# A change to a kernel

A Trainium2 kernel in raw Bass. Each change is traced through the code before it is run; then its result is given, and at the end why.

## The inputs

From the reference program:

~~~python
D_MODEL = 2048
BATCH = 1
SEQ = 256
DEPTH = 1
CTX_LEN = 256
GRID_W = 64
ATTN_HEADS = 8
ATTN_HEAD_DIM = 64
ATTN_VALUE_DIM = 2 * ATTN_HEAD_DIM
ATTN_WIDTH = ATTN_HEADS * ATTN_VALUE_DIM
QK_WIDTH = 2 * ATTN_HEADS * ATTN_HEAD_DIM
ROPE_THETA = 10000.0
Q_BLOCK = 128
POOL_WINDOWS = (2, 4, 8, 16)
POOL_GROUPS = len(POOL_WINDOWS)
POOL_WIDTH = D_MODEL // 2
POOL_GROUP_DIM = POOL_WIDTH // POOL_GROUPS
N_BRANCHES = 2
D_FF = 4 * D_MODEL
EPS = 1e-6
Q_OFF = 0
K_OFF = Q_OFF + QK_WIDTH
V_OFF = K_OFF + QK_WIDTH
P_OFF = V_OFF + ATTN_WIDTH
G_OFF = P_OFF + POOL_WIDTH
IN_WIDTH = G_OFF + N_BRANCHES * D_MODEL
DEPTH_2 = 2
N_MIXERS = 3
HEAD_DIM = 64
ROPE_DIM = HEAD_DIM // 4
ROPE_THETA_2 = 500000.0
NORM_EPS = 1e-5
A_HEADS = D_MODEL // HEAD_DIM
A_KV_HEADS = A_HEADS // 8
A_GROUP = A_HEADS // A_KV_HEADS
A_WIDTH = A_HEADS * HEAD_DIM
A_KV_WIDTH = A_KV_HEADS * HEAD_DIM
A_IN = 2 * A_WIDTH + 2 * A_KV_WIDTH
A_WINDOW = 128
A_QBLOCK = 128
B_HEADS = D_MODEL // HEAD_DIM
def setup_inputs(seed=0):
    out = dict(first_inputs(seed))
    for name, value in second_inputs(seed + 1).items():
        if name != "x":
            out[name + "_2"] = value
    return out
def setup_inputs(seed=0):
    import zlib
    import numpy as np
    out = dict(_drawn_inputs(seed))
    spreads = {}
    factors = {'q_norm_w': 4.414,
     'k_norm_w': 3.638,
     'lambda_q1': 8.0,
     'lambda_q2': 3.935,
     'norm_w_2': 8.0,
     'final_norm_w_2': 2.784,
     'a_sinks_2': 8.0,
     'b_cmp_k_pos_2': 8.0,
     'b_cmp_k_w1_2': 3.632,
     'b_cmp_k_w2_2': 3.637,
     'b_cmp_v_pos_2': 6.603}
    for name, (base, spread) in spreads.items():
        noise = np.random.default_rng([zlib.crc32(name.encode()), seed]).standard_normal(out[name].shape)
        drawn = base * np.exp(spread * noise) if base else spread * noise
        out[name] = __import__('jax').numpy.asarray(drawn.astype(out[name].dtype))
    for name, factor in factors.items():
        out[name] = (out[name] * factor).astype(out[name].dtype)
    return out
~~~

## The kernel

This version passes the check below. Parts that the changes do not touch are left out, as marked.

~~~python
from contextlib import ExitStack
import concourse.bass as bass
import concourse.mybir as mybir
import numpy as np
F32, F32R, I32 = mybir.dt.float32, mybir.dt.float32r, mybir.dt.int32
ACT = mybir.ActivationFunctionType
ALU = mybir.AluOpType
AX = mybir.AxisListType
P = 128
D = 2048
KT = D // P
NW = 512
UK = 4
L = 256
T = L // P
HEADS1, VD = 8, 128
W1 = 1024
EPS1, EPS2 = 1e-6, 1e-5
LAM_INIT = 0.8 - 0.6
HD = 64
KVG = 4
# ... lines 22 to 29 left out
UNIT, GROUP = {}, {}
UNITS = _g = 0
for _name, _nu, _ng in PHASES:
    UNIT[_name], GROUP[_name] = UNITS, _g
# ... lines 34 to 53 stand in the diff
for _e in range(4):
    for _i in CONDITIONS_MLP:
        LOADED_BEHIND[UNIT["mlp"] + 16 * _e + _i] += ["sum"]
LOADS = CONDITIONS_FIRST * ["mod"]
for _u in range(UNITS):
# ... lines 59 to 64 left out
BUILD = {}
_b = 0
# ... lines 67 to 73 stand in the diff
OUT_ORDER = [(0, 0), (0, 1), (0, 2), (1, 0), (1, 1), (1, 2), (0, 3), (1, 3)] + [(n, k) for n in (2, 3) for k in range(4)]
OUT_DONE = {6: 0, 7: 1, 11: 2, 15: 3}
# ... lines 76 to 82 stand in the diff
         12: ("turn", "b_ks"), 13: ("norm", 1), 14: ("turn", "b_kw"), 15: ("turn", "b_q2")}
def plus(base, step, i):
    return base if i is None else base + step * i
def dit_kernel(nc, a, out):
    ctx = ExitStack()
    sb = lambda n, s, d=F32: ctx.enter_context(nc.sbuf_tensor(n, s, d))
    sem = lambda n: ctx.enter_context(nc.semaphore(n))
    v3 = lambda ap, n: ap.rearrange("p (t n) -> p t n", n=n)
    raw = sb("raw", [P, 4, UK, NW])
    whi = sb("whi", [P, 2, UK, NW], F32R)
    wlo = sb("wlo", [P, 2, UK, NW], F32R)
    xhi = sb("xhi", [P, KT, L], F32R)
    xlo = sb("xlo", [P, KT, L], F32R)
    with nc.sbuf_tensor("hhi", [P, 8, L], F32R) as hhi, nc.sbuf_tensor("hlo", [P, 8, L], F32R) as hlo:
        pass
    qkv = sb("qkv", [P, 10240])
    with nc.sbuf_tensor("front", [P, 8192], F32), nc.sbuf_tensor("ghi", [P, KT, L], F32R) as ghi, \
            nc.sbuf_tensor("glo", [P, KT, L], F32R) as glo:
        pass
    with nc.sbuf_tensor("front2", [P, 12288], F32), nc.sbuf_tensor("chi", [P, 4, L], F32R) as chi, \
            nc.sbuf_tensor("clo", [P, 4, L], F32R) as clo:
        pass
    arena = sb("arena", [P, 16384])
    res, rows, big = arena[:, 0:4096], arena[:, 4096:8192], arena[:, 8192:16384]
    res3, rows3 = v3(res, D), v3(rows, D)
    ident = sb("ident", [P, P])
    cols1 = sb("cols1", [P, P])
    cols2 = sb("cols2", [P, V_END])
    modcol = sb("modcol", [P, 64])
# ... lines 112 to 116 left out
    mean, rstd, neghalf = sb("mean", [P, 12]), sb("rstd", [P, 12]), sb("neghalf", [P, 12])
    lam = sb("lam", [P, 8])
    m8, s8 = sb("m8", [P, 2, 8]), sb("s8", [P, 2, 8])
# ... lines 120 to 124 left out
    vec1, vec2 = big[:, 2048:2176], big[:, 2176:2304]
    lamv = v3(big[:, 2304:2560], HD)
    qkw = v3(big[:, 2560:2688], HD)
    qkws = v3(big[:, 2688:2816], HD)
    rcos, rsin = v3(big[:, 2816:3200], HD), v3(big[:, 3200:3584], HD)
    posf, ang, angk, invf = (v3(big[:, 3584 + 16 * n:3600 + 16 * n], ROT) for n in range(4))
# ... lines 131 to 136 stand in the diff
    front_out = {("q", 0): qk6[:, 0:2], ("k", 0): qk6[:, 2:4], ("k", 1): qk6[:, 4:6], ("v", 0): v1[:, 0:2], ("v", 1): v1[:, 2:4],
                 ("u", 0): u_rows}
    gates = v3(big, 2 * D)
# ... lines 140 to 142 left out
    band = rows[:, 2048:4096].rearrange("p (s g n) -> p s g n", s=2, g=4)
    poolw = big[:, 6144:8192].rearrange("p (g c n) -> p g c n", g=4, c=2)
    cosw, sinw = v3(tab[:, 0:384], HD), v3(tab[:, 384:768], HD)
# ... lines 146 to 155 stand in the diff
    cond_sum, ones = qkv[:, 4096:6144], sel[:, 0:P]
    mix_tile = lambda kt: 2 * (kt // 4) + kt % 2 + 8 * (kt % 4 // 2)
# ... lines 158 to 204 left out
    acc = ctx.enter_context(nc.psum_tensor("acc", [P, 4, NW], F32))
    turn = ctx.enter_context(nc.psum_tensor("turn", [P, 2, NW], F32))
    aux = ctx.enter_context(nc.psum_tensor("aux", [P, 2, NW], F32))
# ... lines 208 to 210 left out
    hi_ready, lo_ready = sem("hi_ready"), sem("lo_ready")
    units_used, cond_used, shared_done = sem("units_used"), sem("cond_used"), sem("shared_done")
    acc_freed = sem("acc_freed")
    turned = sem("turned")
    hi_rounded, xt_ready = sem("hi_rounded"), sem("xt_ready")
    act_chain, dve_chain = sem("act_chain"), sem("dve_chain")
    params_in, setup_turned, cols_ready = sem("params_in"), sem("setup_turned"), sem("cols_ready")
    silu_exp, modw_ready = sem("silu_exp"), sem("modw_ready")
    sumsq_ready, mean_ready, rstd_ready = sem("sumsq_ready"), sem("mean_ready"), sem("rstd_ready")
# ... lines 220 to 225 stand in the diff
    slab_ready, slab_turned, slabT_ready = sem("slab_ready"), sem("slab_turned"), sem("slabT_ready")
    scores1, max1, exp1, attn1 = sem("scores1"), sem("max1"), sem("exp1"), sem("attn1")
    attn_turned, attnT_ready, head_out, head_done = sem("attn_turned"), sem("attnT_ready"), sem("head_out"), sem("head_done")
    head_sq = sem("head_sq")
    cond_summed, norm_columns, norm_taken = sem("cond_summed"), sem("norm_columns"), sem("norm_taken")
    y_done, y_ready, head_turned, headT_ready, up_hi, up_ready = (sem(n) for n in (
        "y_done", "y_ready", "head_turned", "headT_ready", "up_hi", "up_ready"))
    first_rows_done, first_rows_added = sem("first_rows_done"), sem("first_rows_added")
    x_in = [sem(f"x_in{n}") for n in range(4)]
# ... lines 235 to 252 left out
        b, rows = FRONT_PRODUCTS[p % 12]
# ... lines 254 to 256 left out
        (quarter, n) = divmod(p, 12)
        b, rows = FRONT_PRODUCTS[n]
        if FRONT[b][0] in "kv" and rows == 0:
# ... lines 260 to 279 left out
    def _(sp):
        count = {"load": 0, "plain": 0, "mod": 0, "sum": 0}
        def load(kind, src, narrow=False):
# ... lines 283 to 303 left out
        def load_unit(src, narrow=False):
# ... lines 305 to 313 left out
                for k in range(4):
                    load_unit(w[k * 512:(k + 1) * 512, c0 + j * NW:c0 + (j + 1) * NW])
# ... lines 316 to 327 stand in the diff
        for j in range(4):
            for k in range(4):
# ... lines 330 to 351 left out
        for t, half, through, n in ((0, 0, final_act, 1), (0, 1, final_act, 2), (1, 0, final_dve, 1), (1, 1, final_act, 3)):
            cols = slice(half * W1, (half + 1) * W1)
            sp.wait_ge(through, n)
            sp.dma_start(out[t * P:(t + 1) * P, cols], rows3[:, t, cols]).then_inc(out_sent, 16)
        sp.wait_ge(out_sent, 64)
# ... lines 357 to 365 stand in the diff
            (vec2[V_NORM_A:V_POOL, :], a["norm_w"].rearrange("l (r n) -> (l r) n", n=P)),
            (vec2[V_POOL:V_SUBLN, :], a["pool_scale"].rearrange("(r n) -> r n", n=P)),
# ... lines 368 to 382 stand in the diff
            pool.tensor_tensor(rstd_o, mean_o, neghalf[:, 0:1], ALU.pow).then_inc(rstd_ready, 1)
        def root(n, width, i=None, per=0, first=0):
# ... lines 385 to 391 stand in the diff
        pool.dma_start(poolw, a["pool_w"].rearrange("g (c p) n -> p g c n", p=P)).then_inc(pool_in, 16)
        root(RMS["att1"], 12)
# ... lines 394 to 402 left out
        for n in range(4):
            cols = slice(n * NW, (n + 1) * NW)
# ... lines 405 to 414 left out
        at = ATTN["a"]
# ... lines 416 to 442 left out
    def _(act):
# ... lines 444 to 446 left out
        def split_halves(first, n, i=None, per=0, loads=0):
            loads = loads or per
            for k, half in ((h // 2, h % 2) for h in range(first, first + n)):
                if k < UNITS:
                    n = LOAD_OF_UNIT[k]
                    if half == 0:
                        act.wait_ge(raw_in[n % 4], plus(16 * (n // 4 + 1), 4 * loads, i))
                    if k >= 2:
                        act.wait_ge(units_used, plus(2 * k - 3 + half, 2 * per, i))
                    on = slice(half * UK // 2, (half + 1) * UK // 2)
                    act.activation(whi[:, k % 2, on], raw[:, n % 4, on], ACT.Copy).then_inc(hi_ready, 1)
        def split(u, n, i=None, per=0, loads=0):
            split_halves(2 * u, 2 * n, i, per, loads)
        def group_done(last, i=None, per=0):
# ... lines 461 to 463 left out
        def build(g, k, dst, scale=None, shift=None, i=None, per=0):
            bank = turn[:, g % 2, :]
# ... lines 466 to 473 left out
            else:
                if g % 8 >= 2:
                    act.wait_ge(xt_ready, g - 1)
                for n in range(2):
                    ins = act.activation(mtmp[:, g % 2, n * L:(n + 1) * L], bank[:, n * L:(n + 1) * L],
# ... lines 479 to 497 stand in the diff
            act.activation(modrow1, aux[:, 0, :], ACT.Copy).then_inc(modrow_ready, 1)
        def front_build(n):
            quarter, rows, pair = n // 4, n // 2 % 2, n % 2
            scale, shift = ((scale_x, shift_x), (scale_ctx, shift_ctx))[rows]
            dst = (xhi[:, 4 * quarter + 2 * pair:4 * quarter + 2 * pair + 2, :], chi[:, 2 * pair:2 * pair + 2, :])[rows]
            act.wait_ge(turned, n + 1)
            act.wait_ge(cond_ready, quarter + 1)
            if n >= 2:
                act.wait_ge(xt_ready, n - 1)
            if rows:
                act.wait_ge(units_used, 16 * quarter)
            for c in range(2):
                kt = 4 * quarter + 2 * pair + c
                ins = act.activation(mtmp[:, n % 2, c * L:(c + 1) * L], turn[:, n % 2, c * L:(c + 1) * L], ACT.Identity,
                                     scale=scale[:, kt:kt + 1], bias=shift[:, kt:kt + 1])
            link(ins)
            act.activation(dst.rearrange("p k n -> p (k n)"), mtmp[:, n % 2, :], ACT.Copy).then_inc(hi_rounded, 1)
        def take_product(p):
            front_done(act, p)
# ... lines 517 to 528 stand in the diff
                products = [12 * quarter + p for p, (c, _) in enumerate(FRONT_PRODUCTS) if c == b]
                if quarter == 0 and len(products) == 2:
                    take_product(products[0])
# ... lines 532 to 542 stand in the diff
                if quarter == 1 and b == 0:
                    act.wait_ge(lam_sum, 1)
                    act.activation(lam[:, 2:4], lam[:, 0:2], ACT.Exp).then_inc(lam_done, 1)
# ... lines 546 to 548 left out
                if quarter == 3 and b in (3, 4):
                    for n in range(2 * (b - 3), 2 * (b - 3) + 2):
                        act.wait_ge(pooled, n + 1)
                        act.activation(dT[:, 2 * n:2 * n + 2, :].rearrange("p k n -> p (k n)"), turn[:, n % 2, :], ACT.Copy)\
                           .then_inc(pooled_copied, 1)
        u0, g0 = UNIT["att"], GROUP["att"]
# ... lines 555 to 571 left out
        for h in range(HEADS1):
            act.wait_ge(slab_turned, 1 + (h + 1))
            act.activation(slabT, aux_flat[:, 0:768], ACT.Copy).then_inc(slabT_ready, 1)
            def exponentials(t):
                act.wait_ge(max1, plus(t + 1, T, h))
# ... lines 577 to 580 left out
            def copy_probs(t):
                act.wait_ge(attn_turned, plus(t + 1, T, h))
# ... lines 583 to 589 stand in the diff
                copy_pool(h)
# ... lines 591 to 612 left out
        u0 = UNIT["up"]
# ... lines 614 to 644 left out
        u0 = 2 * UNIT["mlp"]
# ... lines 646 to 658 left out
        def quarter(e, u0, b0, loads=16):
# ... lines 660 to 702 left out
        u0 = UNIT["a_in"]
# ... lines 704 to 781 left out
        u0, g0 = UNIT["b_att"], GROUP["b_att"]
# ... lines 783 to 850 left out
    def _(dve):
# ... lines 852 to 854 left out
        def split_halves(first, n, i=None, per=0):
            for k, half in ((h // 2, h % 2) for h in range(first, first + n)):
                if k < UNITS:
                    on = slice(half * UK // 2, (half + 1) * UK // 2)
                    dve.wait_ge(hi_ready, plus(2 * k + 1 + half, 2 * per, i))
                    dve.tensor_tensor(wlo[:, k % 2, on], raw[:, LOAD_OF_UNIT[k] % 4, on], whi[:, k % 2, on].bitcast(F32), ALU.subtract)\
                       .then_inc(lo_ready, 1)
        def split(u, n, i=None, per=0):
            split_halves(2 * u, 2 * n, i, per)
        def group_done(last, i=None, per=0):
# ... lines 865 to 867 left out
        def build(g, k, hi, lo, scale=None, shift=False, i=None, per=0):
# ... lines 869 to 880 left out
        def left_operand_of_conditions():
            sc = silu_c[:, :, :].rearrange("p c k -> p k c")
            dve.memset(cflat[:, 2 * KT:], 0.0).then_inc(modw_ready, 1)
            dve.tensor_copy(cvec, sc).then_inc(modw_ready, 1)
        def mean_of_blocks(t, sums, eps):
            dve.wait_ge(sumsq_ready, sums)
            link(dve.tensor_reduce(mean[:, t:t + 1], sq_part[:, t:t + 1], AX.X, ALU.add))
# ... lines 888 to 899 stand in the diff
            at = (0 if shift else 32) + 8 * quarter
            dve.wait_ge(modcol_ready, 1 + m + 1)
            dve.tensor_copy(modcol[:, at:at + 8], aux[:, 1, 0:8]).then_inc(modcol_taken, 1)
            if shift:
                k0, k1 = 4 * quarter, 4 * quarter + 4
                dve.wait_ge(modcol_taken, 1 + m + 1)
                dve.wait_ge(cols_ready, 2)
                for c, (sc, sh) in enumerate(((scale_x, shift_x), (scale_ctx, shift_ctx))):
                    link(dve.tensor_tensor(sc[:, k0:k1], mc[:, c, 16 + k0:16 + k1], cols1[:, 16 + k0:16 + k1], ALU.add))
                    link(dve.scalar_tensor_tensor(sc[:, k0:k1], sc[:, k0:k1], 1.0, cols2[:, V_NORM1 + k0:V_NORM1 + k1], ALU.add,
                                                  ALU.mult))
                    ins = dve.tensor_tensor(sh[:, k0:k1], mc[:, c, k0:k1], cols1[:, k0:k1], ALU.add)
                ins.then_inc(cond_ready, 1)
        def front_build(n):
            to = 2 * (n % 2) + (0 if n // 2 % 2 else 4 * (n // 4))
            hi, lo = (chi, clo) if n // 2 % 2 else (xhi, xlo)
            dve.wait_ge(hi_rounded, n + 1)
            flat = lambda x: x[:, to:to + 2, :].rearrange("p k n -> p (k n)")
            dve.tensor_tensor(flat(lo), mtmp[:, n % 2, :], flat(hi).bitcast(F32), ALU.subtract).then_inc(xt_ready, 1)
# ... lines 919 to 957 left out
        def prepare(h, i, root):
            src = qk6[:, :, bass.ds(h * P, P)]
            dve.wait_ge(rstd_ready, root)
            link(dve.tensor_tensor(pairs_of(slab), pairs_of(src),
                                   bc(rstd[:, 0:12].rearrange("p (s c) -> p s c", c=2).unsqueeze(3), [P, 6, 2, HD]), ALU.mult), i)
            sw = sinw.rearrange("p s (f two d) -> p s f two d", f=2, two=2)
            for c in range(2):
                for two in range(2):
                    ins = dve.tensor_tensor(halves(slab2)[:, :, c, :, two, :], halves(slab)[:, :, c, :, 1 - two, :],
                                            sw[:, :, :, two, :], ALU.mult)
            link(ins, i)
            link(dve.tensor_tensor(pairs_of(slab), pairs_of(slab), bc(cosw.unsqueeze(2), [P, 6, 2, HD]), ALU.mult), i)
            dve.tensor_tensor(slab, slab, slab2, ALU.add).then_inc(slab_ready, 1)
# ... lines 971 to 986 left out
        norm_summed = 0
        def sum_for_norm(count):
            for c in range(norm_summed, norm_summed + count):
                if c >= 8 and c % 4 == 0:
                    dve.wait_ge(norm_columns, c // 4 - 1)
                sum_rows(norm_sums[c // 4], SUM["norm"] + c, c % 4, range(UK))
            return norm_summed + count
        take_front_condition(0)
        take_front_condition(1)
        front_build(0)
# ... lines 997 to 1020 stand in the diff
                    dve.wait_ge(lam_done, 1)
                    link(dve.tensor_tensor(lam[:, 4:5], lam[:, 2:3], lam[:, 3:4], ALU.subtract))
                    link(dve.tensor_scalar(lam[:, 5:6], lam[:, 4:5], LAM_INIT, None, ALU.add))
# ... lines 1024 to 1043 stand in the diff
                dve.scalar_tensor_tensor(prob[:, 0, :], prob[:, 0, :], s8[:, 0, 0:1], prob[:, 1, :], ALU.mult, ALU.subtract)\
                   .then_inc(attn1, 1)
            def output(t):
                root = RMS["att1"] + (2 if last else 3) + t
                dve.wait_ge(head_sq, 1 + (plus(t + 1, T, h)))
                link(dve.tensor_tensor_reduce(out=osq, in0=orow[:, t, :], in1=orow[:, t, :], scale=1.0, scalar=0.0, op0=ALU.mult,
                                              op1=ALU.add, accum_out=mean_o), i)
                dve.tensor_scalar(mean_o, mean_o, 1.0 / VD, EPS1, ALU.mult, ALU.add).then_inc(mean_ready, 1)
                dve.wait_ge(rstd_ready, plus(root, 3, h))
                ins = dve.tensor_scalar(orow[:, t, :], orow[:, t, :], rstd_o, 1.0 - LAM_INIT, ALU.mult, ALU.mult)
                if t == 0:
# ... lines 1055 to 1073 stand in the diff
            output(1)
        with dve.Fori(0, HEADS1 - 1) as h:
# ... lines 1076 to 1081 left out
        dve.wait_ge(norm_taken, 1)
# ... lines 1083 to 1186 left out
        def quarter(e, u0, g0, b0, s0, last=False, conditions=False):
# ... lines 1188 to 1336 left out
                dve.tensor_copy(at["probT"][q % 2][:, 512:512 + 2 * keys], turn[:, 1, 0:2 * keys]).then_inc(probsT_ready[1], 1)
# ... lines 1338 to 1473 left out
        cols = slice(3 * NW, 4 * NW)
# ... lines 1475 to 1486 left out
        dve.wait_ge(rstd_ready, RMS["final"] + 2)
        dve.tensor_scalar(rows3[:, 1, 0:W1], rows3[:, 1, 0:W1], rstd[:, 1:2], None, ALU.mult).then_inc(final_dve, 1)
    @block.tensor
    def _(pe):
        for signal, n in ((modcol_ready, 1), (slab_turned, 1)):
            pe.sem_inc(signal, n)
        def multiply(u, k, k_units, bank0, k_first=0, hi=xhi, lo=xlo, i=None, per=0, tiles=range(UK), used=True, tile=lambda kt: kt,
# ... lines 1494 to 1509 stand in the diff
        def last_units(u, bank0, hi, lo, tile=lambda kt: kt, between=None):
            for t in range(T):
# ... lines 1512 to 1517 left out
        def product(u0, g, k_units, k_first=0, hi=xhi, lo=xlo, built=None, i=None, per=0, g_count=0, g_per=0):
# ... lines 1519 to 1524 left out
        def condition(c, k, bank):
            n = LOAD_OF_COND[c]
            pe.wait_ge(raw_in[n % 4], 16 * (n // 4 + 1))
            for kk in range(UK):
                kt = UK * k + kk
# ... lines 1530 to 1536 left out
        def front_columns(m):
            pe.wait_ge(modrow_ready, m + 1)
            pe.wait_ge(modcol_taken, 1 + m)
# ... lines 1540 to 1550 stand in the diff
            quarter, src, pair = n // 4, (res3, rows3)[n // 2 % 2], n % 2
            if n >= 2:
                pe.wait_ge(xt_ready, n - 1)
            for k in range(2):
                for t in range(T):
                    kt = 4 * quarter + 2 * pair + k
                    mm = pe.transpose(turn[:, n % 2, k * L + t * P:k * L + (t + 1) * P], src[:, t, kt * P:(kt + 1) * P], ident[:, :])
            mm.then_inc(turned, 1)
        def turn_rows(name, src, pairs=range(8), i=None, per=0, ready=None):
# ... lines 1560 to 1572 left out
        def first_group(name, build, src, hi=xhi, lo=xlo, ready=None):
# ... lines 1574 to 1582 left out
        def turned_groups(name, count, build, src):
            first_group(name, build, src)
            product(UNIT[name] + 4, GROUP[name] + 1, 4, built=built(build), g_count=GROUP[name] + 1)
            groups(name, count // 2 - 1, first=2, build=build)
        def groups(name, turns, first=0, build=None):
            with pe.Fori(0, turns) as i:
# ... lines 1589 to 1610 stand in the diff
                pe.wait_ge(acc_freed, p - 1)
            for part in range(2):
                pe.wait_ge(xt_ready, 4 * quarter + 2 * rows + part + 1)
                hi, lo, k_first = (chi, clo, 0) if rows else (xhi, xlo, 4 * quarter)
# ... lines 1615 to 1632 stand in the diff
                pe.wait_ge(pool_in, 16)
# ... lines 1634 to 1646 left out
        u0, g0 = UNIT["att"], GROUP["att"]
# ... lines 1648 to 1665 left out
        for h in range(HEADS1):
# ... lines 1667 to 1676 left out
            def turn_probs(t):
                pe.wait_ge(attn1, plus(t + 1, T, h))
                for k in range(4):
                    mm = pe.transpose(aux[:, 0, k * P:(k + 1) * P], prob[:, 0, k * P:(k + 1) * P], ident[:, :])
                mm.then_inc(attn_turned, 1)
            def output(t):
                pe.wait_ge(attnT_ready, plus(t + 1, T, h))
                pe.wait_ge(head_sq, 1 + plus(t, T, h))
# ... lines 1685 to 1697 stand in the diff
            fill(0)
            pe.wait_ge(slabT_ready, h + 1)
            scores(0)
            if h < 4:
# ... lines 1702 to 1707 stand in the diff
            fill(2)
# ... lines 1709 to 1713 left out
        u0, g0 = UNIT["up"], GROUP["up"]
        def sum_rows(b):
            pe.wait_ge(cond_summed, SUM["gates"] + (4 * b + 4 if b < 4 else 32))
            pe.wait_ge(modcol_taken, 1 + CONDITIONS1 + (b if b < 4 else b - 1))
            total, bank = (gate_sum[b % 2], 1) if b < 4 else (cond_sum[:, (b - 4) * NW:(b - 3) * NW], b % 2)
# ... lines 1719 to 1735 left out
        u0, g0 = UNIT["wo"], GROUP["wo"]
# ... lines 1737 to 1753 left out
        u0, g0 = UNIT["mlp"], GROUP["mlp"]
# ... lines 1755 to 1780 left out
        def quarter(e, u0, g0, b0, s0, first=False, last=False):
# ... lines 1782 to 1831 left out
        u0, g0 = UNIT["a_in"], GROUP["a_in"]
        for g in range(5):
            pe.wait_ge(acc_freed, g0 + g - 1)
            for k in range(4):
# ... lines 1836 to 1838 left out
                if g == 0 and k == 0:
                    turn_rows("a", res3, (6, 7), ready=lambda g: pe.wait_ge(res_done, 4))
# ... lines 1841 to 1844 left out
                    turn_queries("a", g - 2)
# ... lines 1846 to 1861 stand in the diff
            n, k = OUT_ORDER[i]
            multiply(UNIT[name] + i, k, 4, 2 * ((GROUP[name] + n) % 2), 0, ghi, glo, tiles=tiles)
        def attention(name):
# ... lines 1865 to 1867 left out
            def fill(half):
                u, part = divmod(half, 2)
# ... lines 1870 to 1993 left out
        u0, g1 = UNIT["b_att"], GROUP["b_att"]
# ... lines 1995 to 2006 left out
        for kt in range(KT):
# ... lines 2008 to 2082 left out
    tok = np.arange(L)
# ... lines 2084 to 2131 left out
~~~

## The check

Each version is built for the chip and then run in the instruction-level simulator with its race detector on. The run must end, and the outputs must be finite and agree with the reference within bounds. A version can fail by a data race, a semaphore race, a deadlock, NaN or inf, wrong values, a read of memory that it has not written, or a refusal by the build. The simulator fills memory that was never written with NaN and refuses most reads of bytes that still belong to an earlier tile.

## Change 1, to the kernel above

~~~diff
--- before.py
+++ after.py
@@ -34,20 +34,20 @@
     UNITS, _g = UNITS + _nu, _g + _ng
 FRONT = [("u", 0), ("u", 1), ("k", 0), ("k", 1), ("q", 0), ("q", 1), ("v", 0), ("v", 1)]
 FRONT_COLS = {"q": 0, "k": W1, "v": 2 * W1, "u": 3 * W1}
-FRONT_CONDITIONS = (1, 1, 2, 2, 2, 0, 0, 0)
+FRONT_CONDITIONS = ((0, 1, 2, 1, 2, 2, 1, 1), (1, 1, 1, 1, 1, 1, 1, 1), (1, 1, 1, 1, 1, 1, 0, 0))
+CONDITION_DONE, COLUMNS_AT = (3, 1, 1), (4, 2, 2)
+FRONT_SUMS = ((0, 0, 1, 1, 0, 0, 2, 2), (0, 0, 2, 2, 0, 0, 2, 2), (0, 0, 2, 2, 0, 0, 2, 2), (1, 1, 2, 2, 1, 1, 2, 0))
 FRONT_PRODUCTS = [(b, rows) for b, (name, _) in enumerate(FRONT) for rows in range(2 if name in "kv" else 1)]
 CONDITIONS1 = 8
 CONDITIONS_FIRST = 8
-CONDITIONS_AT = [n for _ in range(3) for n in FRONT_CONDITIONS]
+CONDITIONS_AT = [n for quarter in FRONT_CONDITIONS for n in quarter]
 SUM = {"norm": 0, "gates": 32, "mlp": 48}
-SUMS_BEFORE = 3 * [(0, 0, 1, 1, 1, 1, 1, 1)] + [(1, 1, 1, 1, 1, 1, 0, 0)]
-SUMS_AFTER = 3 * [(0, 0, 0, 0, 0, 0, 1, 1)] + [(0, 0, 1, 1, 0, 0, 0, 0)]
-SUM_COLUMNS = {(1, 0): 1, (2, 0): 3, (3, 0): 5, (0, 6): 0, (1, 6): 2, (2, 6): 4, (3, 4): 6, (3, 7): 7}
+SUM_COLUMNS = {(0, 7): 0, (1, 3): 1, (1, 7): 2, (2, 3): 3, (2, 7): 4, (3, 2): 5, (3, 4): 6, (3, 7): 7}
 CONDITIONS_UP, CONDITIONS_WO, CONDITIONS_MLP = (1, 3, 5, 7, 9, 11, 13, 15), (2, 3, 5, 6, 7, 9, 10, 11), (4, 6, 11, 13)
 LOADED_BEHIND = {u: [] for u in range(UNITS)}
 for _u in range(32):
-    LOADED_BEHIND[_u + 2] += SUMS_AFTER[_u // 8][_u % 8] * ["sum"] + (CONDITIONS_AT[_u] if _u < 24 else 0) * ["mod"]
-    LOADED_BEHIND[_u + 2] += (SUMS_BEFORE[(_u + 1) // 8][(_u + 1) % 8] if _u < 31 else 0) * ["sum"]
+    LOADED_BEHIND[_u + 2] += (CONDITIONS_AT[_u] if _u < 24 else 0) * ["mod"]
+    LOADED_BEHIND[_u + 2] += (FRONT_SUMS[(_u + 1) // 8][(_u + 1) % 8] if _u < 31 else 0) * ["sum"]
 for _name, _at in (("up", CONDITIONS_UP), ("wo", CONDITIONS_WO)):
     for _i in _at:
         LOADED_BEHIND[UNIT[_name] + _i] += ["sum"]
@@ -67,7 +67,7 @@
 for _name, _nb in BUILDS:
     BUILD[_name] = _b
     _b += _nb
-RMS = {"rows": 0, "att1": 1, "mlp": 25, "a": 27, "b": 28, "final": 29}
+RMS = {"rows": 0, "ctx": 1, "att1": 2, "mlp": 26, "a": 28, "b": 29, "final": 30}
 ATTN = {"a": {"slots": 2, "halves": 2, "slot0": 0, "round0": 0, "group0": 0, "z": "a_z", "out": "a_out"},
         "b": {"slots": 4, "halves": 1, "slot0": 16, "round0": 8, "group0": KVG, "z": "b_z", "out": "b_out"}}
 ROUNDS = 8
@@ -76,7 +76,7 @@
 NEXT_ROWS = {9: (0, 1), 10: (2, 3), 13: (4, 5)}
 FLAT = {n: i for i, n in enumerate(("a_k", "a_q0", "a_q1", "a_q2", "a_q3", "b_kc", "b_vc", "b_q0", "b_q1", "b_ks", "b_kw",
                                     "b_q2", "b_q3"))}
-SMALL = 19
+SMALL, SMALL_FIRST = 11, 8
 V_NORM1, V_NORM2, V_NORM_A, V_NORM_B, V_POOL, V_SUBLN, V_KPOS, V_VPOS, V_END = 0, 16, 32, 48, 64, 72, 73, 89, 105
 STEPS = {0: ("turn", "b_kc"), 2: ("hidden", 0), 4: ("turn_hidden", 0), 5: ("out", 0), 6: ("turn", "b_vc"),
          7: ("turn", "b_q0"), 8: ("hidden", 1), 9: ("turn", "b_q1"), 10: ("turn_hidden", 1), 11: ("out", 1),
@@ -131,6 +131,7 @@
     scale_ctx, shift_ctx = big[:, 3648:3664], big[:, 3664:3680]
     junk = big[:, 4096:6144]
     norm_sums = [res[:, 0:NW], rows[:, 0:NW]] + 3 * [res[:, 0:NW], res[:, NW:2 * NW]]
+    c_rows = big[0:32, 3744:3872]
     qk6 = v3(qkv[:, 0:6144], W1)
     v1 = v3(qkv[:, 6144:10240], W1)
     u_rows = v3(big[:, 6144:8192], W1)
@@ -146,10 +147,10 @@
     heads = v3(res[:, 0:2048], L)
     prob = v3(rows[:, 0:1024], NW)
     probT = rows[:, 1792:2304]
-    slab2 = v3(rows[:, 0:768], P)
+    slab2 = v3(rows[:, 3072:3840], P)
     slab = v3(rows[:, 1024:1792], P)
     slabT = rows[:, 2304:3072]
-    orow, osq = v3(rows[:, 3840:4096], VD), rows[:, 3200:3328]
+    orow, osq = v3(rows[:, 3840:4096], VD), sb("osq", [P, VD])[:, :]
     upa, upb = v3(res[:, 0:1024], NW), v3(res[:, 1024:2048], NW)
     yacc = v3(big[:, 0:4096], D)
     gated_out = v3(qkv[:, 0:1024], NW)
@@ -220,6 +221,7 @@
     normed = sem("normed")
     modcol_ready, modcol_taken = sem("modcol_ready"), sem("modcol_taken")
     modrow_ready, bias_in, c_in, rows_in = sem("modrow_ready"), sem("bias_in"), sem("c_in"), sem("rows_in")
+    ctx_in, first_params_in, b_mod_in = sem("ctx_in"), sem("first_params_in"), sem("b_mod_in")
     cond_ready, lam_done, sin_arg, sin_done = sem("cond_ready"), sem("lam_done"), sem("sin_arg"), sem("sin_done")
     lam_sum, half_set = sem("lam_sum"), sem("half_set")
     pool_in, pooled, pooled_copied = sem("pool_in"), sem("pooled"), sem("pooled_copied")
@@ -316,12 +318,16 @@
         def output_blocks(w):
             for n, k in OUT_ORDER:
                 load_unit(w[k * 512:(k + 1) * 512, n * NW:(n + 1) * NW])
-        for _ in range(CONDITIONS_FIRST):
+        for c in range(CONDITIONS_FIRST):
             load_condition()
+            if c == 3:
+                sp.dma_start(res3, a["x"].rearrange("(t p) n -> p t n", p=P)).then_inc(rows_in, 16)
         for quarter in range(4):
-            for name, j in FRONT:
+            for b, (name, j) in enumerate(FRONT):
                 c0 = FRONT_COLS[name] + j * NW
                 load_unit(a["w_in"][quarter * 512:(quarter + 1) * 512, c0:c0 + NW])
+                if (quarter, b) == (0, 1):
+                    sp.dma_start(rows3, a["ctx"].rearrange("(t p) n -> p t n", p=P)).then_inc(ctx_in, 16)
         for h in range(HEADS1):
             for k in range(4):
                 load_unit(a["w_in"][k * 512:(k + 1) * 512, 2 * D + h * NW:2 * D + (h + 1) * NW])
@@ -357,9 +363,7 @@
     @block.gpsimd
     def _(pool):
         pool.memset(neghalf[:, :], -0.5).then_inc(half_set, 1)
-        pool.dma_start(res3, a["x"].rearrange("(t p) n -> p t n", p=P)).then_inc(rows_in, 16)
-        pool.dma_start(rows3, a["ctx"].rearrange("(t p) n -> p t n", p=P)).then_inc(rows_in, 16)
-        small = [
+        first = [
             (sel[:, :], a["c_sel"]),
             (vec2[V_NORM1:V_NORM2, :], a["norm_attn_w"].rearrange("(r n) -> r n", n=P)),
             (vec2[V_NORM2:V_NORM_A, :], a["norm_mlp_w"].rearrange("(r n) -> r n", n=P)),
@@ -368,15 +372,16 @@
             (vec2[V_SUBLN:V_KPOS, :], a["subln_w"].rearrange("(r n) -> r n", n=P)),
             (vec2[V_KPOS:V_VPOS, :], a["kpos"].rearrange("(l two) d -> l (two d)", two=2)),
             (vec2[V_VPOS:V_END, :], a["vpos"].rearrange("(l two) d -> l (two d)", two=2)),
+        ]
+        small = [
             (qkw[:, 0, :], a["q_norm_w"].partition_broadcast(P)), (qkw[:, 1, :], a["k_norm_w"].partition_broadcast(P)),
             (rcos, a["c_cos"]), (rsin, a["c_sin"]), (invf[:, 0, :], a["c_invf"]),
             (pos2[:, :], a["positions"].rearrange("(t p) -> p t", p=P)),
             (sinks[:, :], a["sinks"].partition_broadcast(P)),
         ] + [(lamv[:, n, :], a[f"lam{n}"].partition_broadcast(P)) for n in range(4)]
-        assert len(small) == SMALL
-        for dst, src in small:
-            slow = {"allow_slow_non_contiguous": True} if dst.dtype == I32 else {}
-            pool.dma_start(dst, src, **slow).then_inc(params_in, 16)
+        assert (len(first), len(small)) == (SMALL_FIRST, SMALL)
+        for dst, src in first:
+            pool.dma_start(dst, src).then_inc(first_params_in, 16)
         pool.wait_ge(half_set, 1)
         def root_of_output(n, i=None):
             pool.wait_ge(mean_ready, plus(n + 1, 3, i))
@@ -385,7 +390,12 @@
             pool.wait_ge(mean_ready, plus(n + 1, per, i))
             at = slice(first, first + width)
             pool.tensor_tensor(rstd[:, at], mean[:, at], neghalf[:, 0:width], ALU.pow).then_inc(rstd_ready, 1)
-        root(RMS["rows"], 4)
+        root(RMS["rows"], 2)
+        pool.wait_ge(turned, 2)
+        for dst, src in small:
+            slow = {"allow_slow_non_contiguous": True} if dst.dtype == I32 else {}
+            pool.dma_start(dst, src, **slow).then_inc(params_in, 16)
+        root(RMS["ctx"], 2, first=2)
         pool.wait_ge(turned, BUILD["mix"])
         pool.dma_start(band, a["c_band"]).then_inc(pool_in, 16)
         pool.wait_ge(pooled, 4)
@@ -479,19 +489,23 @@
                                          ACT.Identity, scale=scale(k + n), bias=shift(k + n))
                 link(ins)
                 act.activation(out2, mtmp[:, g % 2, :], ACT.Copy).then_inc(hi_rounded, 1)
+        act.dma_start(c_rows[0:16], a["c"].rearrange("(r n) -> r n", n=P)).then_inc(c_in, 16)
+        act.dma_start(c_rows[16:32], a["c_ctx"].rearrange("(r n) -> r n", n=P)).then_inc(c_in, 16)
         act.dma_start(ident[:, :], a["c_ident"]).then_inc(c_in, 16)
-        act.dma_start(vec1[96:112, :], a["c"].rearrange("(r n) -> r n", n=P)).then_inc(c_in, 16)
-        act.dma_start(vec1[112:128, :], a["c_ctx"].rearrange("(r n) -> r n", n=P)).then_inc(c_in, 16)
-        act.dma_start(vec1[0:96, :], a["b_mod"].rearrange("(r n) -> r n", n=P)).then_inc(c_in, 16)
+        act.dma_start(vec1[0:96, :], a["b_mod"].rearrange("(r n) -> r n", n=P)).then_inc(b_mod_in, 16)
+        act.wait_ge(half_set, 1)
+        act.activation(m8[:, 0, :], neghalf[:, 0:8], ACT.Silu)
         act.wait_ge(setup_turned, 1)
-        act.activation(cols1[:, :], aux[:, 0, 0:P], ACT.Copy).then_inc(cols_ready, 1)
+        act.activation(cols1[:, 96:128], aux[:, 0, 0:32], ACT.Copy).then_inc(cols_ready, 1)
         act.wait_ge(cols_ready, 1)
         act.activation(silu_c[:, :, :].rearrange("p c k -> p (c k)"), cols1[:, 96:128], ACT.Silu).then_inc(silu_exp, 1)
-        act.wait_ge(rows_in, 32)
-        for i in range(4):
+        def first_squares(i):
             if i > 0:
                 act.wait_ge(sumsq_ready, i)
             act.activation(junk, arena[:, i * D:(i + 1) * D], ACT.Square, accum_out=lam[:, 4 + i:5 + i]).then_inc(sumsq_ready, 1)
+        act.wait_ge(rows_in, 16)
+        for i in range(T):
+            first_squares(i)
         def copy_front_condition(m):
             act.wait_ge(cond_used, 4 * m + 4)
             act.wait_ge(modcol_ready, 1 + m)
@@ -517,12 +531,16 @@
             act.activation(front_destination(p), banks(p), ACT.Copy).then_inc(acc_freed, 1)
         copy_front_condition(0)
         act.wait_ge(setup_turned, 2)
-        act.activation(cols2[:, :], turn[:, 0, 0:V_END], ACT.Copy).then_inc(cols_ready, 1)
+        act.activation(cols1[:, 0:96], turn[:, 0, 0:96], ACT.Copy)
+        act.activation(cols2[:, :], turn[:, 0, P:P + V_END], ACT.Copy).then_inc(cols_ready, 1)
         copy_front_condition(1)
         front_build(0)
         split_halves(0, 1)
         front_build(1)
         split_halves(1, 3)
+        act.wait_ge(ctx_in, 16)
+        for i in range(T, 2 * T):
+            first_squares(i)
         for quarter in range(4):
             for b in range(8):
                 u = 8 * quarter + b
@@ -532,11 +550,12 @@
                 split(u + 2, 1)
                 if quarter == 0:
                     take_product(products[-1])
-                if b < 2:
-                    front_build(4 * quarter + 2 + b)
+                if b == 1:
+                    for n in range(2):
+                        front_build(4 * quarter + 2 + n)
                 if quarter < 3:
-                    if b in (2, 4):
-                        copy_front_condition(2 * (quarter + 1) + (b == 4))
+                    if b in (CONDITION_DONE[quarter], 5):
+                        copy_front_condition(2 * (quarter + 1) + (b == 5))
                     if b == 6:
                         for n in range(2):
                             front_build(4 * (quarter + 1) + n)
@@ -583,7 +602,7 @@
                 act.activation(probT, aux[:, 0, :], ACT.Copy).then_inc(attnT_ready, 1)
             def copy_output(t):
                 act.wait_ge(head_out, plus(t + 1, T, h))
-                act.activation(orow[:, t, :], aux[:, 1, 0:VD], ACT.Copy).then_inc(head_sq, 1)
+                act.activation(orow[:, t, :], aux[:, 1, t * 2 * VD:t * 2 * VD + VD], ACT.Copy).then_inc(head_sq, 1)
             split(u0 + 2, 1, h, 4)
             exponentials(0)
             if h < 4:
@@ -888,12 +907,16 @@
             dve.tensor_scalar(mean[:, t:t + 1], mean[:, t:t + 1], 1.0 / D, eps, ALU.mult, ALU.add).then_inc(mean_ready, 1)
         dve.wait_ge(silu_exp, 1)
         left_operand_of_conditions()
-        dve.wait_ge(sumsq_ready, 4)
-        dve.tensor_scalar(mean[:, 0:4], lam[:, 4:8], 1.0 / D, EPS1, ALU.mult, ALU.add).then_inc(mean_ready, 1)
-        dve.wait_ge(rstd_ready, 1)
-        for i in range(4):
-            part = arena[:, i * D:(i + 1) * D]
-            dve.tensor_scalar(part, part, rstd[:, i:i + 1], None, ALU.mult).then_inc(normed, 1)
+        def first_mean(t0):
+            dve.wait_ge(sumsq_ready, t0 + T)
+            dve.tensor_scalar(mean[:, t0:t0 + T], lam[:, 4 + t0:4 + t0 + T], 1.0 / D, EPS1, ALU.mult, ALU.add).then_inc(mean_ready, 1)
+        def first_norm(t0):
+            dve.wait_ge(rstd_ready, t0 // T + 1)
+            for i in range(t0, t0 + T):
+                part = arena[:, i * D:(i + 1) * D]
+                dve.tensor_scalar(part, part, rstd[:, i:i + 1], None, ALU.mult).then_inc(normed, 1)
+        first_mean(0)
+        first_norm(0)
         mc = modcol[:, :].rearrange("p (s c) -> p c s", c=2)
         def take_front_condition(m):
             quarter, shift = divmod(m, 2)
@@ -997,24 +1020,31 @@
         split_halves(0, 1)
         front_build(1)
         split_halves(1, 3)
+        first_mean(T)
         for quarter in range(4):
             for b in range(8):
                 products = [12 * quarter + p for p, (c, _) in enumerate(FRONT_PRODUCTS) if c == b]
-                norm_summed = sum_for_norm(SUMS_BEFORE[quarter][b])
+                sums = FRONT_SUMS[quarter][b]
+                norm_summed = sum_for_norm(min(sums, 1))
                 if quarter and len(products) == 2:
                     add_product(products[0])
+                if (quarter, b) == (3, 7):
+                    dve.wait_ge(pooled, 4)
+                    prepare(0, None, RMS["att1"] + 1)
+                norm_summed = sum_for_norm(max(sums - 1, 0))
                 split(8 * quarter + b + 2, 1)
-                norm_summed = sum_for_norm(SUMS_AFTER[quarter][b])
+                if (quarter, b) == (0, 0):
+                    first_norm(T)
+                if quarter < 3 and b in (COLUMNS_AT[quarter] + 1, 6):
+                    take_front_condition(2 * (quarter + 1) + (b == 6))
                 if quarter:
                     add_product(products[-1])
-                if b < 2:
-                    front_build(4 * quarter + 2 + b)
-                if quarter < 3:
-                    if b in (3, 5):
-                        take_front_condition(2 * (quarter + 1) + (b == 5))
-                    if b == 6:
-                        for n in range(2):
-                            front_build(4 * (quarter + 1) + n)
+                if b == 1:
+                    for n in range(2):
+                        front_build(4 * quarter + 2 + n)
+                if quarter < 3 and b == 6:
+                    for n in range(2):
+                        front_build(4 * (quarter + 1) + n)
                 if quarter == 0 and b == 4:
                     tables()
                 if quarter == 1 and b == 1:
@@ -1024,20 +1054,19 @@
                 if quarter == 3 and b == 5:
                     dve.wait_ge(acc_freed, 12 * quarter + 8)
                     mean_squares(0, None)
-                if quarter == 3 and b == 6:
-                    prepare(0, None, RMS["att1"] + 1)
         dve.wait_ge(norm_columns, 8)
-        dve.tensor_copy(modcol[:, :], aux[:, 1, 8:72]).then_inc(norm_taken, 1)
+        dve.tensor_copy(modcol[:, :], aux[:, 1, 448:512]).then_inc(norm_taken, 1)
         u0 = UNIT["att"]
         def low_up(g):
             dve.wait_ge(up_hi, g + 1)
             src = dT[:, 2 * g:2 * g + 2, :] if g < 4 else heads[:, 2 * g - 8:2 * g - 6, :]
             dve.tensor_tensor(xlo[:, 2 * g:2 * g + 2, :], src, xhi[:, 2 * g:2 * g + 2, :].bitcast(F32), ALU.subtract).then_inc(up_ready, 1)
         def head(h, i, last=False):
-            def probabilities(t):
+            def maximum(t):
                 dve.wait_ge(scores1, plus(t + 1, T, h))
                 link(dve.tensor_reduce(lam[:, 0:2], turn[:, :, :], AX.X, ALU.max), i)
                 dve.tensor_scalar(lam[:, 0:2], lam[:, 0:2], -(HD ** -0.5), None, ALU.mult).then_inc(max1, 1)
+            def probabilities(t):
                 dve.wait_ge(exp1, 1 + (plus(t + 1, T, h)))
                 link(dve.reciprocal(s8[:, 0, 0:2], lam[:, 2:4]), i)
                 link(dve.tensor_scalar(prob[:, 1, :], prob[:, 1, :], s8[:, 0, 1:2], lam[:, 5:6], ALU.mult, ALU.mult), i)
@@ -1055,19 +1084,21 @@
                     link(ins, i)
                 else:
                     ins.then_inc(head_done, 1)
-            split(u0 + 2, 1, h, 4)
-            probabilities(0)
-            split(u0 + 3, 1, h, 4)
             if not last:
                 dve.wait_ge(slab_turned, 1 + plus(1, 1, h))
                 mean_squares(h + 1, i)
+            split(u0 + 2, 1, h, 4)
+            maximum(0)
+            probabilities(0)
+            split_halves(2 * (u0 + 3), 1, h, 4)
+            if not last:
+                prepare(h + 1, i, plus(RMS["att1"] + 2, 3, h))
+            maximum(1)
+            split_halves(2 * (u0 + 3) + 1, 1, h, 4)
             probabilities(1)
             split(u0 + 4, 1, h, 4)
             output(0)
-            dve.wait_ge(attn_turned, plus(2, T, h))
-            if not last:
-                prepare(h + 1, i, plus(RMS["att1"] + 2, 3, h))
-            else:
+            if last:
                 for g in range(4):
                     low_up(g)
             split(u0 + 5, 1, h, 4)
@@ -1494,16 +1525,16 @@
                      rows=range(T)):
             for kk in tiles:
                 if kk % 2 == 0:
-                    pe.wait_ge(lo_ready, plus(2 * u + 1 + kk // 2, 2 * per, i))
+                    pe.wait_ge(hi_ready, plus(2 * u + 1 + kk // 2, 2 * per, i))
                 kt = k_first + UK * k + kk
                 w_hi, w_lo = whi[:, u % 2, kk], wlo[:, u % 2, kk]
-                for t in rows:
-                    bank = acc[:, bank0 + t, :]
-                    tok = slice(t * P, (t + 1) * P)
-                    pe.matmul(bank, hi[:, tile(kt), tok], w_hi, start=kt == k_first, stop=False, skip_group_check=True)
-                    pe.matmul(bank, hi[:, tile(kt), tok], w_lo, start=False, stop=False, skip_group_check=True)
-                    mm = pe.matmul(bank, lo[:, tile(kt), tok], w_hi, start=False, stop=kt == k_first + UK * k_units - 1,
-                                   skip_group_check=True)
+                for x, w in ((hi, w_hi), (lo, w_hi), (hi, w_lo)):
+                    if w is w_lo and kk % 2 == 0:
+                        pe.wait_ge(lo_ready, plus(2 * u + 1 + kk // 2, 2 * per, i))
+                    for t in rows:
+                        mm = pe.matmul(acc[:, bank0 + t, :], x[:, tile(kt), t * P:(t + 1) * P], w,
+                                       start=kt == k_first and x is hi and w is w_hi,
+                                       stop=kt == k_first + UK * k_units - 1 and w is w_lo, skip_group_check=True)
                 if kk % 2 == 1 and used:
                     mm.then_inc(units_used, 1)
             return mm
@@ -1540,11 +1571,11 @@
             for s in range(4):
                 mm = pe.matmul(aux[:, 1, 2 * s:2 * s + 2], modrow1[:, s * P:(s + 1) * P], sel[:, P:P + 2], start=True, stop=True)
             mm.then_inc(modcol_ready, 1)
-        def norm_column(g):
+        def norm_column(g, columns):
             pe.wait_ge(cond_summed, 4 * g + 4)
-            pe.wait_ge(modcol_taken, 1 + min(2 * (g // 2) + 4, CONDITIONS1))
+            pe.wait_ge(modcol_taken, 1 + columns)
             for s in range(4):
-                at = 8 + 8 * g + 2 * s
+                at = 448 + 8 * g + 2 * s
                 mm = pe.matmul(aux[:, 1, at:at + 2], norm_sums[g][:, s * P:(s + 1) * P], sel[:, 0:2], start=True, stop=True)
             mm.then_inc(norm_columns, 1)
         def front_rows(n):
@@ -1589,22 +1620,24 @@
                 for n in range(2):
                     product(UNIT[name] + 4 * (first + n), GROUP[name] + first + n, 4, built=built(build), i=i, per=8,
                             g_count=GROUP[name] + first + n, g_per=2)
-        pe.wait_ge(c_in, 64)
-        pe.transpose(aux[:, 0, 0:P], vec1, ident[:, :]).then_inc(setup_turned, 1)
+        pe.wait_ge(c_in, 48)
+        pe.transpose(aux[:, 0, 0:32], c_rows, ident[0:32, 0:32]).then_inc(setup_turned, 1)
         pe.wait_ge(modw_ready, 2)
         for c in range(4):
             front_condition(c)
-        pe.wait_ge(params_in, 16 * SMALL)
+        pe.wait_ge(first_params_in, 16 * SMALL_FIRST)
+        pe.wait_ge(b_mod_in, 16)
+        pe.transpose(turn[:, 0, 0:96], vec1[0:96, :], ident[0:96, 0:96])
+        pe.transpose(turn[:, 0, P:P + V_END], vec2[0:V_END, :], ident[0:V_END, 0:V_END]).then_inc(setup_turned, 1)
         front_columns(0)
-        pe.transpose(turn[:, 0, 0:V_END], vec2[0:V_END, :], ident[0:V_END, 0:V_END]).then_inc(setup_turned, 1)
         for c in range(4):
             front_condition(4 + c)
-        pe.wait_ge(normed, 4)
+        pe.wait_ge(normed, T)
         pe.wait_ge(cols_ready, 2)
         front_rows(0)
         front_rows(1)
         front_columns(1)
-        next_condition = 8
+        next_condition, columns = 8, 2
         for p, (quarter, (b, rows)) in enumerate((q, x) for q in range(4) for x in FRONT_PRODUCTS):
             shared, u = FRONT[b][0] in "kv", 8 * quarter + b
             if p >= 2:
@@ -1615,18 +1648,23 @@
                 mm = multiply(u, 0, 1, 2 * (p % 2), k_first, hi, lo, tiles=(2 * part, 2 * part + 1), used=rows == shared)
             if shared and rows == 0:
                 mm.then_inc(shared_done, 1)
-            if b < 2:
-                front_rows(4 * quarter + 2 + b)
+            if b == 1:
+                if quarter == 0:
+                    pe.wait_ge(normed, 2 * T)
+                for n in range(2):
+                    front_rows(4 * quarter + 2 + n)
             if rows == 0 and (quarter, b) in SUM_COLUMNS:
-                norm_column(SUM_COLUMNS[quarter, b])
+                norm_column(SUM_COLUMNS[quarter, b], columns)
             if quarter < 3:
                 if (b, rows) == (6, 0):
+                    front_columns(2 * (quarter + 1) + 1)
                     front_rows(4 * (quarter + 1))
                     front_rows(4 * (quarter + 1) + 1)
                 if rows == shared:
-                    if b in (3, 5):
-                        front_columns(2 * (quarter + 1) + (b == 5))
-                    for _ in range(FRONT_CONDITIONS[b]):
+                    if b == COLUMNS_AT[quarter]:
+                        front_columns(2 * (quarter + 1))
+                    columns = 2 * (quarter + 1) + (b >= COLUMNS_AT[quarter]) + (b >= 6)
+                    for _ in range(FRONT_CONDITIONS[quarter][b]):
                         front_condition(next_condition)
                         next_condition += 1
             elif rows == shared and b in (3, 4):
@@ -1685,13 +1723,10 @@
                 if h and t == 0:
                     pe.wait_ge(headT_ready, h)
                 for k in range(4):
-                    mm = pe.matmul(aux[:, 1, 0:VD], probT[:, k * P:(k + 1) * P], v1[:, k, h * VD:(h + 1) * VD],
+                    mm = pe.matmul(aux[:, 1, t * 2 * VD:t * 2 * VD + VD], probT[:, k * P:(k + 1) * P], v1[:, k, h * VD:(h + 1) * VD],
                                    start=k == 0, stop=k == 3)
                 mm.then_inc(head_out, 1)
             pe.wait_ge(slab_ready, h + 1)
-            if h == 0:
-                pe.wait_ge(norm_taken, 1)
-            pe.wait_ge(head_sq, 1 + (2 * h))
             for s in range(6):
                 mm = pe.transpose(aux_flat[:, s * P:(s + 1) * P], slab[:, s, :], ident[:, :])
             mm.then_inc(slab_turned, 1)
@@ -1702,6 +1737,8 @@
                 pool_product(h)
             fill(1)
             turn_probs(0)
+            if h == 1:
+                pe.wait_ge(norm_taken, 1)
             if h:
                 turn_head(h - 1)
             scores(1)
@@ -1846,16 +1883,16 @@
         def multiply_gate(u, k, tiles):
             for kk in tiles:
                 if kk % 2 == 0:
-                    pe.wait_ge(lo_ready, 2 * u + 1 + kk // 2)
+                    pe.wait_ge(hi_ready, 2 * u + 1 + kk // 2)
                 kt = UK * k + kk
-                for c in range(4):
-                    bank = acc[:, 2 + c // 2, c % 2 * L:(c % 2 + 1) * L]
-                    cols = slice(c * P, (c + 1) * P)
-                    pe.matmul(bank, whi[:, u % 2, kk, cols], xhi[:, kt, :], start=kt == 0 and c % 2 == 0, stop=False,
-                              skip_group_check=True)
-                    pe.matmul(bank, wlo[:, u % 2, kk, cols], xhi[:, kt, :], start=False, stop=False, skip_group_check=True)
-                    mm = pe.matmul(bank, whi[:, u % 2, kk, cols], xlo[:, kt, :], start=False, stop=kt == KT - 1,
-                                   skip_group_check=True)
+                w_hi, w_lo = whi[:, u % 2, kk], wlo[:, u % 2, kk]
+                for w, x in ((w_hi, xhi), (w_hi, xlo), (w_lo, xhi)):
+                    if w is w_lo and kk % 2 == 0:
+                        pe.wait_ge(lo_ready, 2 * u + 1 + kk // 2)
+                    for c in range(4):
+                        mm = pe.matmul(acc[:, 2 + c // 2, c % 2 * L:(c % 2 + 1) * L], w[:, c * P:(c + 1) * P], x[:, kt, :],
+                                       start=kt == 0 and c % 2 == 0 and w is w_hi and x is xhi,
+                                       stop=kt == KT - 1 and w is w_lo, skip_group_check=True)
                 if kk % 2 == 1:
                     mm.then_inc(units_used, 1)
         def multiply_out(name, i, tiles=range(UK)):
~~~

### Trace

1. The hunks in order.
- Schedule tables: `FRONT_CONDITIONS` becomes per quarter; `CONDITION_DONE`, `COLUMNS_AT`, `FRONT_SUMS` are new; `SUM_COLUMNS` and `LOADED_BEHIND` are rewritten.
- `RMS` gains `"ctx"`, later entries shift by one; `SMALL` splits into 11 and 8.
- New `c_rows` in `big`; `slab2` moves to `rows[:, 3072:3840]`; `osq` gets its own 512-byte buffer.
- New semaphores `ctx_in`, `first_params_in`, `b_mod_in`.
- Sync queue takes the `x` and `ctx` loads; Pool splits the small loads and the root.
- Act: new setup order, split squares, `front_build` at b 1, new `copy_front_condition` places.
- `copy_output` and PE's `output` place t=1 at aux column 256.
- Vector: split first mean and norm, regrouped sums, new `take_front_condition` places, `prepare(0)` at (3,7), reordered `head`.
- PE: `multiply` and `multiply_gate` wait `hi_ready` then `lo_ready`; new setup; `norm_column(g, columns)` at aux column 448; new column places; `head_sq` and `norm_taken` waits removed or moved.

2. Setup. Does the first transpose read written bytes? `c_rows` gets two DMAs and `ident` one, all on `c_in`, and PE waits 48, the full count. `c_rows` lies at 3744:3872 of `big`, clear of the printed `shift_ctx` (ends 3680) and `junk` (starts 4096). `vec1[0:96]` and `vec2` are covered by `b_mod_in` 16 and `first_params_in` 128. `front_rows(0)` rewrites `turn` bank 0 only after `pe.wait_ge(cols_ready, 2)`, which closes that reuse.

3. Root counts. `root(RMS["rows"], 2)` meets `mean_ready` 1, ctx 2, the head-0 root 3. `prepare(0)` waits 3. In head h=0 the squares of head 1 give 4 = `RMS["att1"] + 2`, then output 0 gives 5 = att1 + 3. Head 7 has only two, so the total before mlp is 2+1+21+2 = 26. This matches.

4. Condition counts. Quarter 0 sums to 10, quarter 1 to 8, quarter 2 to 6; with the first 8 that is 32. Copy m=2 at b 3 needs `cond_used` 12: 8+0+1+2+1 = 12. Copy m=3 at b 5 needs 16: plus 2+2 = 16. Quarter 1: m=4 at b 1 needs 20: 18+1+1 = 20. m=5 at b 5 needs 24, reached. Quarter 2 likewise gives 28 and 32. `FRONT_SUMS` totals 6+8+8+10 = 32. No shortage.

5. `multiply`: is `w_lo` read before it is written? `pe.wait_ge(lo_ready, ...)` precedes the first `w_lo` pass of each even kk, and kk+1 belongs to the same half. Start falls on the first hi·w_hi and stop on the last w_lo. Sound.

6. Is the new norm column wait satisfiable? First trip, (0,7): FRONT b=6 and b=7 are `v`, shared. After (6, rows 1), `columns` = 2+1+1 = 4, so `norm_column(0, 4)` waits `modcol_taken` 5. With one initial count (`front_columns(0)` already needs 1; the increment is in omitted lines), that means takes 0 to 3. Take 3 is at Vector step (0,6), after `split(8)`. Unit 8 needs `units_used` for unit 6, supplied by (6, rows 1), which PE issues before (7,0). This one goes through. `cond_summed` 4 is reached at (0,6).

7. Middle trip, (1,3), b=3 being `("k", 1)`, shared. PE at b=2, rows 1, does `front_columns(4)` and sets `columns` = 4 + (2 >= 2) + 0 = 5. At b=3, rows 0, it multiplies unit 11 with `used=rows == shared`, that is 0 == True, false: no `units_used` increment. Next comes `norm_column(1, 5)`, which waits `modcol_taken` 6, hence takes 0 to 4. Only after that does PE go to b=3, rows 1, where unit 11 increments `units_used`.

8. Where is take 4? In the Vector loop, `b in (COLUMNS_AT[quarter] + 1, 6)` with `COLUMNS_AT[1]` = 2 gives b=3, so take 4 stands in step (1,3). It follows `split(8 * quarter + b + 2, 1)`, which is `split(13)`. That split waits `hi_ready` 2*13+1 = 27.

9. Who gives `hi_ready` 27? Act's `split_halves` for k=13, half 0: `act.wait_ge(units_used, plus(2 * k - 3 + half, ...))` = 23. Units 0 to 10 supply 22. The 23rd is unit 11's first half, issued only in (1,3) rows 1. Might another increment supply it? The printed waits fix the scale: `front_build` waits `16 * quarter`, two per unit for eight units, so no spare count exists in this phase, and PE's printed initial increments are only `modcol_ready` and `slab_turned`.

10. The cycle: PE waits in `norm_column(1, 5)` for take 4; Vector waits in `split(13)`, ahead of take 4, for Act's hi half; Act waits for unit 11's rows-1 pass, which stands behind `norm_column(1, 5)` on PE. Each queue issues in order, so none can step past its wait. Could take 4 have happened earlier? Take m=4 appears once, at (1,3). The offset of one is confirmed by `dve.wait_ge(modcol_taken, 1 + m + 1)` directly after the take's own increment. The cycle stands; (2,3) repeats it with `columns` 7.

11. Remaining places. `slab2` overlaps `band` (2048:4096 of `rows`); `dve.wait_ge(pooled, 4)` precedes `prepare(0)`, which closes it for the prepare. Scratch used by `mean_squares` is in omitted lines; at (3,5) it stands behind `acc_freed` 44, whose product 43 follows the pooling on PE anyway. `norm_sums[1]` in `rows[:, 0:NW]` is first written at (0,7), after `front_build(3)` at (0,1). The ctx squares and first norm are gated by `ctx_in`, `sumsq_ready` 4 and `rstd_ready` 2, and PE waits `normed` 4. No earlier race appears before (1,3).

12. Weighing: the data movement up to (1,3) looks ordered, and the three-engine cycle there arises on every schedule, since it rests only on in-order queues and fixed counts. The forecast is a deadlock in quarter 1 of the front phase, with PE in the `modcol_taken` wait, Vector on `hi_ready` and Act on `units_used`.

Verdict before the run: it deadlocks (chance of passing: 5 in 100).

### Result

The version deadlocked.

~~~text
DeadlockException: Deadlock detected!
simulate(): machine quiescent with 26 timeline(s) still parked — deadlock:
  Core 0: DVE waits for ACT, ACT waits for PE, PE waits for DVE.
  The program has branches, so an instruction said to be still to come may never run.
  Core 0: DVE is stuck at I-4119 (TensorTensor, kernel.py:879): hi_ready (Sem104) is 26 and must be >= 27. ACT I-1262 (Activation, kernel.py:467) woul
~~~

## Trying a fix

Steps 7 to 10 found this cycle. DVE's `hi_ready` 26 against 27 is `split(13)`; ACT, cut off in the message, waits for unit 11's `units_used` 23, and PE stands in `norm_column(1, 5)`. `SUM_COLUMNS` must place columns 1 and 3 after the shared unit's second pass.

~~~diff
--- before.py
+++ after.py
@@ -43,5 +43,5 @@
 CONDITIONS_AT = [n for quarter in FRONT_CONDITIONS for n in quarter]
 SUM = {"norm": 0, "gates": 32, "mlp": 48}
-SUM_COLUMNS = {(0, 7): 0, (1, 3): 1, (1, 7): 2, (2, 3): 3, (2, 7): 4, (3, 2): 5, (3, 4): 6, (3, 7): 7}
+SUM_COLUMNS = {(0, 7): 0, (1, 4): 1, (1, 7): 2, (2, 4): 3, (2, 7): 4, (3, 2): 5, (3, 4): 6, (3, 7): 7}
 CONDITIONS_UP, CONDITIONS_WO, CONDITIONS_MLP = (1, 3, 5, 7, 9, 11, 13, 15), (2, 3, 5, 6, 7, 9, 10, 11), (4, 6, 11, 13)
 LOADED_BEHIND = {u: [] for u in range(UNITS)}
~~~

At (1, 4) and (2, 4) units 11 and 19 have been released in full, so `split(13)` and `split(21)` finish and takes 4 and 6 follow. `columns` stays 5 and 7, so the bank's guard is kept. Vector next needs these norm columns at (1, 7) and (2, 7), after their new places. The main risk is a later race that the deadlock hid, in `head` or around the removed `head_sq` wait. Chance of passing: 72 in 100.

The patched version failed with a data race.

~~~text
PsumBankConflict: PSUM bank conflict (core 0): DVE READ(aux) and the earlier PE WRITE(aux) both use PSUM bank 7, partitions 0-31, and nothing orders them: the earlier instruction is PE instruction #1433 and engine DVE is only synchronized with PE instructions through #1427. Two engines may not access one 2048-byte PSUM bank within the same 32-partition quadrant at the same time, reads included and whether or not their bytes overlap (here partitions 0-127 on PE and 0-127 on DVE): the bank is one single-ported RAM per partition and the hardware does not arbitrate. On trn2 the NEFF runs to completion and NRT reports TRAINIUM_NC_ERROR_TYPE_PSUM_COLLISION (NRT_EXEC_COMPLETED_WITH_ERR, code 1004), a colliding read can return corrupted data and a colliding Activation or DVE write is mostly dropped; measured for every pairing of a PE write, an Activation read or write and a DVE read or write in one block, clean across quadrants and across banks. Order the two with a semaphore wait, or put them on different banks. (neuron-cc's scheduler fences such pairs, in a pass concourse does not run; Til
~~~

### A second try, on top of the first

The first fault is gone: the run leaves the front phase and reaches another fault. Banks are numbered through `acc` (0 to 3), `turn` (4, 5) and `aux` (6, 7), so bank 7 is `aux[:, 1]`. PE is six instructions past #1427, and head 0 has six slab transposes; likely #1433 is the sixth. Those with `s` 4 and 5 fill columns 512 to 767 of `aux_flat`, in that bank, while DVE may still read `aux[:, 1, 448:512]` into `modcol`. The change moved the `norm_taken` wait from before them to head 1. Distinct columns do not separate two engines in one bank, as the Trainium skill's PSUM page says. The removed `head_sq` wait is the same slip: `copy_output(1)` reads bank 7 on ACT. Both waits belong before `s == 4`; the first four transposes stay in bank 6.

~~~diff
--- before.py
+++ after.py
@@ -1729,4 +1729,8 @@
             pe.wait_ge(slab_ready, h + 1)
             for s in range(6):
+                if s == 4:
+                    if h == 0:
+                        pe.wait_ge(norm_taken, 1)
+                    pe.wait_ge(head_sq, 1 + 2 * h)
                 mm = pe.transpose(aux_flat[:, s * P:(s + 1) * P], slab[:, s, :], ident[:, :])
             mm.then_inc(slab_turned, 1)
@@ -1738,6 +1742,4 @@
             fill(1)
             turn_probs(0)
-            if h == 1:
-                pe.wait_ge(norm_taken, 1)
             if h:
                 turn_head(h - 1)
~~~

DVE's copy and ACT's output copies now precede every later slab write to bank 7. The passing version had both waits earlier in the same PE order, with the same counts, so they can be met: the copies depend on PE work already issued. Bank 6 is covered, since `output` waits `attnT_ready` for the last `copy_probs`. A hidden race in the reordered `head` remains the chief risk, as some of its scratch lies in left-out lines. Chance of passing: 77 in 100.

The patched version passed the check.

The pass confirms both orders together: neither `if s == 4:` wait was tested alone, so no run shows the `head_sq` one to be needed, and the version was not run on a chip. The printed part of the message names neither the transpose nor the `modcol` copy; both are read from the order of the printed lines, and lines 1648 to 1665 before head 0 are left out. The two patches together cure both faults. The overlap removed by the last one, of each head's last two slab transposes with the copies out of `aux[:, 1]`, is the one that breaks the bank rule. The first try's "must place columns 1 and 3" is too strong: take 4 could instead stand ahead of `split(13)`.

## Why change 1 failed

For the deadlock the rule is arithmetic in the code with in-order queues: a wait between two passes over a unit must not depend on a step that needs the second pass. In the kernel before the change, column 1 stood at `(1, 0)` and waited 1 + 4 = 5, met by take 3 of the previous quarter. A chip would hang on the changed version as well (not run).

For the collision the rule is one engine at a time in a bank and quadrant. Before the change, `norm_taken` and `head_sq` both stood ahead of all six slab transposes.

The trace in hindsight. The trace reached the cause of the deadlock: steps 7 to 10 decided it and hold. The result settles step 9's doubt about a spare `units_used` count. Step 11 rested partly on left-out `mean_squares` lines and judged overlap by bytes; neither it nor any other step weighed the `norm_taken` and `head_sq` waits that step 1 lists as removed or moved. The second fault lay there, hidden until the cycle was broken. The patched version puts both waits back, ahead of the two transposes that enter the shared bank.

To carry over. When a wait on one engine moves between two passes over the same unit, find the increment that meets it and list every wait ahead of that increment on its own queue. Check that none needs the pass still to come, directly or through a third engine. When a wait before a PSUM write is removed, look for another engine's access anywhere in that bank within the same 32-partition quadrants, not only in the same columns.
